# A change to a kernel

A Trainium2 kernel in raw Bass. Each change is traced through the code before it is run; then its result is given, and at the end why.

## The inputs

From the reference program:

~~~python
D_MODEL = 1024
BATCH = 1
SEQ = 256
DEPTH = 1
N_MEM = 256
D_MIX = D_MODEL
DN_HEADS = 4
DN_HEAD_DIM = 128
DN_WIDTH = DN_HEADS * DN_HEAD_DIM
CONV_WIDTH = 4
CHUNK = 64
S5_WIDTH = D_MIX - DN_WIDTH
S5_CH_PER_GROUP = 16
S5_GROUPS = S5_WIDTH // S5_CH_PER_GROUP
S5_STATE = 64
X_HEADS = 4
X_HEAD_DIM = D_MODEL // X_HEADS
D_FF = -(-8 * D_MODEL // (3 * 256)) * 256
EPS = 1e-6
OFF_Q = 0
OFF_K = OFF_Q + DN_WIDTH
OFF_V = OFF_K + DN_WIDTH
OFF_Z = OFF_V + DN_WIDTH
OFF_A = OFF_Z + DN_WIDTH
OFF_B = OFF_A + DN_HEADS
OFF_U = OFF_B + DN_HEADS
D_IN = OFF_U + S5_WIDTH
DEPTH_2 = 2
HEAD_DIM = 64
N_HEADS = D_MODEL // HEAD_DIM
N_SB_HEADS = N_HEADS // 2
N_MOBA_HEADS = N_HEADS - N_SB_HEADS
N_FOX_HEADS = N_HEADS
Q_BLOCK = 128
MOBA_BLOCK = 256
MOBA_TOPK = 3
ROPE_THETA = 10000.0
MEM_LEN = 256
XA_HEADS = 4
XA_HEAD_DIM = 64
XA_DIM = XA_HEADS * XA_HEAD_DIM
D_FF_2 = 2816
CONV_WIDTH_2 = 3
RMS_EPS = 1e-6
NEG_INF = -1e9
N_EVEN = (DEPTH_2 + 1) // 2
N_ODD = DEPTH_2 // 2
def setup_inputs(seed=0):
    out = dict(first_inputs(seed))
    for name, value in second_inputs(seed + 1).items():
        if name != "x":
            out[name + "_2"] = value
    return out
def setup_inputs(seed=0):
    import zlib
    import numpy as np
    out = dict(_drawn_inputs(seed))
    spreads = {}
    factors = {'norm_mix_g': 3.097,
     'dn_norm_g': 4.849,
     's5_a_re': 8.0,
     's5_a_im': 3.014,
     's5_b_re': 4.348,
     's5_b_im': 4.272,
     's5_c_re': 4.276,
     's5_c_im': 4.274,
     's5_log_dt': 3.15,
     's5_b_glu': 8.0,
     'norm_x_g': 8.0,
     'norm_mem_g': 8.0,
     'norm_ffn_g': 3.123,
     'norm_mix_g_2': 3.486,
     'norm_xa_g_2': 8.0,
     'norm_mem_g_2': 8.0,
     'norm_ffn_g_2': 2.951,
     'ffn_conv_b_2': 2.914,
     'final_norm_g_2': 2.791}
    for name, (base, spread) in spreads.items():
        noise = np.random.default_rng([zlib.crc32(name.encode()), seed]).standard_normal(out[name].shape)
        drawn = base * np.exp(spread * noise) if base else spread * noise
        out[name] = __import__('jax').numpy.asarray(drawn.astype(out[name].dtype))
    for name, factor in factors.items():
        out[name] = (out[name] * factor).astype(out[name].dtype)
    return out
~~~

## The kernel

This version passes the check below. Parts that the changes do not touch are left out, as marked.

~~~python
from contextlib import ExitStack
import numpy as np
import concourse.bass as bass
from concourse import mybir
P = 128
T = 256
D = 1024
KD = D // P
TT = T // P
F32, F32R, BF16, I32 = mybir.dt.float32, mybir.dt.float32r, mybir.dt.bfloat16, mybir.dt.int32
ACT = mybir.ActivationFunctionType
ALU = mybir.AluOpType
AX = mybir.AxisListType
EPS = 1e-6
NF = 22
# ... lines 16 to 21 left out
LINEARS = [
    ("w_in", "fm", 8, 21), ("m_k1", "fm", 8, 2), ("m_v1", "tok", 8, 2), ("m_k0", "fm", 8, 2), ("m_v0", "tok", 8, 2),
    ("x_v", "tok", 8, 8), ("x_k", "fm", 8, 8), ("glu", "fm", 4, 4), ("w_out", "fm", 8, 8), ("x_q", "fm", 8, 8), ("x_o", "fm", 8, 8), ("ffn0", "ffn", 8, NF),
    ("ab_q", "fm", 8, 8), ("ab_k", "fm", 8, 8), ("ab_v", "tok", 8, 8), ("ab_o", "fm", 8, 8),
    ("m_q0", "fm", 8, 2), ("m_o0", "fm", 2, 8), ("ffn1", "ffn", 8, NF),
    ("fox_q", "fm", 8, 8), ("fox_k", "fm", 8, 8), ("fox_f", "fm", 8, 1), ("fox_v", "tok", 8, 8), ("fox_o", "fm", 8, 8),
    ("m_q1", "fm", 8, 2), ("m_o1", "fm", 2, 8), ("ffn2", "ffn", 8, NF),
]
FIRST, _n = {}, 0
for _name, _kind, _k, _m in LINEARS:
    FIRST[_name] = _n
    _n += 3 * NF if _kind == "ffn" else _k * _m // 8
SLOTS = _n
SHAPE = {name: (k, m) for name, _, k, m in LINEARS}
KIND = {name: kind for name, kind, _, _ in LINEARS}
STEPS = [(name, j) for name in ("w_in", "m_k1", "m_v1", "m_k0", "m_v0", "x_v", "x_k")
# ... lines 38 to 53 left out
PAR, _n = {}, 0
for _name, _w in [("g_mix", 8), ("g_x", 8), ("g_mem", 8), ("g_ffn", 8), ("g_fin", 8), ("g2_mix0", 8), ("g2_mix1", 8),
# ... lines 56 to 60 left out
    PAR[_name] = _n
    _n += _w
PAR_COLS = _n
CON, _n = {}, 0
for _name, _w in [("ident", P), ("ones_d", P), ("ones_h", P), ("mask_le", P), ("levels", 7 * P),
                  ("n_tri", P), ("n_ones", P), ("trow", T),
                  ("inv_freq", 1), ("eps", 1), ("one", 1), ("half_pi", 1)]:
    CON[_name] = _n
    _n += _w
CON_COLS = _n
# ... lines 71 to 109 left out
    def inc(self, label, *events, by=1):
        sem = self.sem(label)
        self.counts[label] += by
        for e in events:
            assert e not in self.events, e
            self.events[e] = (label, self.counts[label])
        return sem, by
# ... lines 117 to 123 left out
def lo_on_pool(s):
    if s < FIRST["glu"]:
        return s % 2 == 1 and s > 2
    for name in ("ffn0", "ffn1", "ffn2"):
        if FIRST[name] <= s < FIRST[name] + 3 * NF:
            return (s - FIRST[name]) % 3 == 2
    return s % 3 == 2
def build(nc, io, known):
    with ExitStack() as ctx:
        sig = Signals(nc, ctx, known)
        inc, at, last = sig.inc, sig.at, sig.last
        def sb(name, shape, dt=F32):
            return ctx.enter_context(nc.sbuf_tensor(name, shape, dt))
        RAW = sb("w_raw", [P, RAW_SLOTS, 1024])
        WHI = sb("w_hi", [P, SPLIT_SLOTS, 1024], F32R)
        WLO = sb("w_lo", [P, SPLIT_SLOTS, 1024], F32R)
        H = sb("h", [P, KD, T])
        AH, AL = sb("a_hi", [P, KD, T], F32R), sb("a_lo", [P, KD, T], F32R)
        BH, BL = sb("b_hi", [P, KD, T], F32R), sb("b_lo", [P, KD, T], F32R)
        K1, V1 = sb("k1", [P, KD, T]), sb("v1", [P, TT, D])
        KM, VM = sb("k_mem2", [P, 2, 2, T]), sb("v_mem2", [P, 2, TT, T])
        PARS, CONS = sb("pars", [P, PAR_COLS]), sb("cons", [P, CON_COLS])
        BFC = sb("bf_consts", [P, 2, P], BF16)
        FOX_SEL = sb("fox_selector", [P, 16], BF16)
        R, MR1, MR2 = (sb(n, [P, T])[:] for n in ("rstd", "mem_rstd1", "mem_rstd2"))
        RC = sb("rstd_cols", [P, 3, TT])
        SQ = sb("squares", [P, 2, T])
        HG = sb("gained", [P, 2, T])
        SMALL = sb("small", [P, 512])
        ARENA_COLS = 18944
        ARENA = sb("arena", [P, ARENA_COLS])
        PS = ctx.enter_context(nc.psum_tensor("banks", [P, 8, 512], F32))
        bank = [PS[:, i, :] for i in range(8)]
# ... lines 157 to 167 left out
        def con(name, w=None, at_=0, rows=slice(0, P)):
            c = CON[name] + at_
            return CONS[rows, c:c + w]
        ident = con("ident", P)
        eps_c, one_c, half_pi_c = con("eps", 1), con("one", 1), con("half_pi", 1)
        def sel(h, lo, n, w=P):
# ... lines 174 to 179 stand in the diff
        Z = area(3072, 4, T)
        U = area(4096, 4, T)
        XS = area(5120, 2, T)
        ER, EI = area(5632, 2, T), area(6144, 2, T)
        VR, VI, TR, TI = (area(6656 + 512 * i, 2, T) for i in range(4))
        TABLES = [(ER, EI)] + [tuple(K1[:, 2 * i:2 * i + 2, :] for i in (0, 1))]
# ... lines 186 to 202 left out
        GATE = sb("gates", [P, 2, T])
        SS = GATE[:, 0, :]
# ... lines 205 to 220 left out
        def _(sp):
            sp.dma_start(PARS[:], io["pars"]).then_inc(*inc("pars_landed", "pars", by=16))
            sp.dma_start(H[:], io["x"]).then_inc(*inc("x_landed", "x", by=16))
            for s in range(SLOTS):
# ... lines 225 to 234 left out
                if s == FIRST["ffn0"] + 8:
                    sp.wait_ge(*at(("h", "f0", 0)))
# ... lines 237 to 248 left out
        def _(pe):
            mm, tp = nc.tensor.matmul, nc.tensor.transpose
            acc = [0]
            def acc_take(n=1):
                t0 = acc[0]
                acc[0] += n
                for t in range(t0, t0 + n):
                    if t >= 2:
                        pe.wait_ge(*at(("acc", t - 2)))
                return t0
# ... lines 259 to 271 left out
            def fm(name, m, x, x_ready, sums=None):
                K = SHAPE[name][0]
                t = acc_take()
                out = bank[t % 2][:, 0:T]
                for k in range(K):
                    b = m * K + k
                    s = FIRST[name] + b // 8
                    if b % 8 == 0:
                        slot_ready(s)
                    if m == 0:
                        if sums:
                            sums(k)
                        pe.wait_ge(*at(x_ready(k)))
                    ins = three(out, blocks(s, b % 8), pair(x, k), k == 0, k == K - 1)
                    ev = ([("slot", s)] if b % 8 == 7 else []) + ([(name, m)] if k == K - 1 else [])
                    if ev:
                        ins.then_inc(*inc("product_done", *ev))
            def tok_slot(name, j, x, x_ready):
                K, M = SHAPE[name]
                w = min(M, 4)
                s = FIRST[name] + j
# ... lines 293 to 311 stand in the diff
            def mean_square(tag, m, out=None):
                pe.wait_ge(*at(("sq", tag, m)))
                ins = mm(bank[2][:, 0:T] if out is None else out, con("ones_d", P), SQ[:, sq_slot(tag, m), :],
                         start=m == 0 and tag != "mem1", stop=m == KD - 1,
                         skip_group_check=tag in ("mem1", "mem2"))
                ins.then_inc(*inc("sums_done", ("sum", tag, m)))
            def rstd_cols(tag, src, b=bank[2]):
                pe.wait_ge(*at(("r", tag)))
# ... lines 320 to 326 stand in the diff
            def s5_turn():
                pe.wait_ge(*at("s5_bb"))
                for c in range(2):
                    for g in range(4):
                        ins = tp(bank[3 + c][:, g * P:(g + 1) * P],
                                 (VR, VI)[c].rearrange("p a b -> p (a b)")[:, g * P:(g + 1) * P], ident)
# ... lines 333 to 440 left out
            for s, (name, j) in enumerate(STEPS):
                x, ready = {"w_in": (A, "x"), "m_k1": (B, "mem2b"), "m_v1": (B, "mem2b"), "m_k0": (A, "mem2a"),
                            "m_v0": (A, "mem2a"), "x_v": (B, "mem1"), "x_k": (B, "mem1")}[name]
# ... lines 444 to 448 left out
                if s == 0:
                    pe.wait_ge(*at("cons"))
                    fm(name, j, x, lambda k: ("a_lo", ready, k), lambda k: mean_square("x", k))
                else:
                    (fm if KIND[name] == "fm" else tok_slot)(name, j, x, lambda k: ("a_lo", ready, k))
# ... lines 454 to 476 left out
            glu = lambda m: fm("glu", m, A, lambda k: ("glu_lo", "glu", k))
# ... lines 478 to 510 left out
                mm(b[:, h * P:(h + 1) * P], VN[:, 2 * h + 1, :], AT[:, 2 * h + 1, :], start=True, stop=False)
                ins = mm(b[:, h * P:(h + 1) * P], S1[:, h, :], QG[:, h, :], start=False, stop=True)
            ins.then_inc(*inc("delta_pe", ("o", 1)))
            glu(3)
            for i in range(4):
                pe.wait_ge(*at(("o_sq", i)))
# ... lines 517 to 527 stand in the diff
                        h = i
                        s = scores_bank(h)
                        if h >= 4:
                            pe.wait_ge(*at(("exp", tag, h - 4)))
                        if h == 0:
                            for e in attention_inputs(tag):
                                pe.wait_ge(*at(e))
                        for tt in range(TT):
                            keys = (tt + 1) * P if causal else T
                            out = s[:, tt * T:tt * T + keys]
                            parts = head_parts(h, dims)
                            for n, (rows, tile) in enumerate(parts):
                                ins = mm(out, q[rows, tile, tt * P:(tt + 1) * P], k[rows, tile, 0:keys],
                                         start=n == 0, stop=n == len(parts) - 1 and not causal and not bias)
                            if bias:
                                pick = FOX_SEL[0:96, h:h + 1]
                                mm(out, CB[0:96, 0, tt * P:(tt + 1) * P], pick.to_broadcast([96, keys]),
                                   start=False, stop=False)
                                mm(out, pick.to_broadcast([96, P]), CB[0:96, 1, 0:keys], start=False, stop=False)
                            if causal:
                                ins = mm(s[:, tt * T + tt * P:tt * T + tt * P + P], BFC[:, 0, :], BFC[:, 1, :],
# ... lines 549 to 553 left out
                    if 2 <= i < heads + 2:
# ... lines 555 to 558 left out
                        for tt in range(TT):
                            for kt in range(tt + 1 if causal else TT):
                                ins = tp(bank[4 + h % 2][:, kt * T + tt * P:kt * T + tt * P + P],
                                         PROB[:, h % 2, tt, kt * P:(kt + 1) * P], ident)
                        ins.then_inc(*inc("turned_done", ("tp", tag, h)))
            def values(tag, h, dims, v, causal, ready, probs):
                pe.wait_ge(*at(ready))
                grp = h // 2 if dims == 64 else h
                if dims == 256 or h % 2 == 0:
                    if grp >= 2:
                        pe.wait_ge(*at(("o_free", tag, grp - 2)))
                    elif tag == "moba":
                        pe.wait_ge(*at(("o_free", "sb", grp + 2)))
                o = bank[6 + grp % 2]
                for dt in range(max(1, dims // P)):
                    for kt in range(TT):
                        lo_t = kt * P if causal else 0
                        c = h * dims + dt * P
                        out = o[64 * (h % 2):64 * (h % 2) + 64, lo_t:T] if dims == 64 else \
                            o[:, dt * T + lo_t:(dt + 1) * T]
                        ins = mm(out, v[:, kt, c:c + min(dims, P)], probs(h, kt)[:, lo_t:T],
# ... lines 580 to 588 stand in the diff
                    if f < NF:
                        for g in range(2):
                            t = acc_take()
                            out = bank[t % 2][:, 0:T]
# ... lines 593 to 598 stand in the diff
                            s += 1
                    if f:
                        slot_ready(s)
                        pe.wait_ge(*at(("act_lo", tag, f - 1)))
                        for m in range(KD):
                            ins = three(bank[4 + m // 2][:, m % 2 * T:m % 2 * T + T], blocks(s, m),
                                        pair(B, (f - 1) % 3), f == 1 and m % 2 == 0, f == NF, check=True)
                            if f == NF and m % 2 and m < KD - 1:
                                ins.then_inc(*inc("product_done", (name, "bank", m // 2)))
                        ins.then_inc(*inc("product_done", ("slot", s), (name, "down", f - 1),
                                                      *([(name, "bank", 3)] if f == NF else [])))
                        s += 1
            ffn("ffn0", "f0")
# ... lines 612 to 621 left out
            for name in ("ab_q", "ab_k"):
                for m in range(KD):
                    fm(name, m, A, lambda k: ("a_lo", "mx0", k), sums_mx0 if name == "ab_q" else None)
# ... lines 625 to 628 left out
            tok("ab_v", A, lambda k: ("a_lo", "mx0", k))
            for i in range(8 + 3):
                if i < 8:
# ... lines 632 to 635 left out
                    if h == 0:
                        for e in attention_inputs("sb"):
# ... lines 638 to 640 left out
                    mm(s[:, T:T + P], KF[rows, tile, P:T], QF[rows, tile, P:T], start=False, stop=True,
                       skip_group_check=True).then_inc(*inc("scores_done", ("s", "sb", h)))
                if i >= 3:
                    values("sb", i - 3, 64, VF, True, ("sb_a", i - 3),
                           lambda h, kt: SBA[:, h % 3, 0:T] if kt == 0 else SBA[:, h % 3, P:384])
                if 1 <= i <= 8:
                    h = i - 1
                    s = scores_bank(h)
                    pe.wait_ge(*at(("sb_sp", h)))
                    M = SBM[:, h % 2, :]
                    mm(s[:, 0:T], con("n_tri", P), M[:, 0:T], start=False, stop=True, skip_group_check=True)
                    mm(s[:, P:T], con("n_ones", P), M[:, T:T + P], start=False, stop=True, skip_group_check=True)
# ... lines 653 to 663 stand in the diff
                    fm(name, m, A, lambda k: ("a_lo", "mx1", k),
                       (lambda k: mean_square("mx1", k)) if name == "fox_q" else None)
            fm("fox_f", 0, A, lambda k: ("a_lo", "mx1", k))
# ... lines 667 to 677 stand in the diff
        @block.scalar
        def _(act):
            do = nc.scalar.activation
            done = [0]
            def ahead(s):
                while done[0] <= min(s + SPLIT_SLOTS - 1, SLOTS - 1):
                    n = done[0]
                    act.wait_ge(*at(("w_raw", n)))
                    if n >= SPLIT_SLOTS:
                        act.wait_ge(*at(("slot", n - SPLIT_SLOTS)))
                    do(WHI[:, n % SPLIT_SLOTS, :], RAW[:, n % RAW_SLOTS, :], ACT.Copy).then_inc(
                        *inc("w_hi_made", ("w_hi", n)))
                    done[0] += 1
# ... lines 691 to 694 left out
            def square(tag, m, src, ready, scale=1.0):
# ... lines 696 to 698 left out
                dst = SS if m == 0 and tag in SUMMED else SQ[:, sq_slot(tag, m), :]
                do(dst, src, ACT.Square, scale=scale).then_inc(*inc("squares", ("sq", tag, m)))
            def hi(tag, m, x, src, ready, after=None, key="a_hi"):
# ... lines 702 to 704 left out
                do(x[0][:, m, :], src, ACT.Copy).then_inc(*inc("input_hi", (key, tag, m)))
            def rstd(tag, dst, src=None, scale=1.0, rows=slice(0, P)):
                act.wait_ge(*at(("sum", tag, KD - 1)))
                do(dst, bank[2][:, 0:T] if src is None else src, ACT.Ln, bias=eps_c).then_inc(*inc("rstd", ("r_ln", tag)))
                act.wait_ge(*at(("r_ln", tag)))
                do(dst, dst, ACT.Exp, scale=-0.5).then_inc(*inc("rstd", ("r", tag)))
# ... lines 711 to 713 left out
            def s5_trig():
                act.wait_ge(*at("s5_turns"))
                do(SMALL[:, 96:112], SMALL[:, 80:96], ACT.Abs).then_inc(*inc("s5_act", "s5_abs"))
                do(SMALL[:, 112:128], SMALL[:, 80:96], ACT.Sin, scale=SIN_2PI)
                do(SMALL[:, 144:160], SMALL[:, 80:96], ACT.Sin, scale=SIN_2PI / 2)
                act.wait_ge(*at("s5_abs"))
                do(SMALL[:, 128:144], SMALL[:, 96:112], ACT.Sin, scale=-SIN_2PI, bias=par("half_pi")).then_inc(
# ... lines 721 to 727 left out
            for m in range(KD):
                square("x", m, H[:, m, :], "x")
                hi("x", m, A, HG[:, m % 2, :], ("hg", "x", m))
                if m == 1:
                    ahead(-2)
                    act.wait_ge(*at("cons"))
            ahead(-1)
            ln_exp()
            rstd("x", R)
            ahead(0)
            silu_set()
            act.wait_ge(*at("c_im"))
            do(CIM, CIM, ACT.Copy, scale=-1.0).then_inc(*inc("s5_act", "s5_cneg"))
            def s5_tables(n):
# ... lines 742 to 745 left out
                do(ei_, TR, ACT.Sin, scale=SIN_2PI).then_inc(*inc("s5_act", ("s5_ei", n)))
                do(er_, TR, ACT.Abs).then_inc(*inc("s5_act", ("s5_eabs", n)))
                act.wait_ge(*at(("s5_eabs", n)))
                do(er_, er_, ACT.Sin, scale=-SIN_2PI, bias=half_pi_c).then_inc(*inc("s5_act", ("s5_e", n)))
            def conv_first(c):
                act.wait_ge(*at(("xs", c)))
                do(QKV[:, c, :], XS[:, c % 2, :], ACT.Copy, scale=par("conv_w", 36 + c)).then_inc(
                    *inc("conv_act", ("tap3", c)))
            def conv_silu(c):
                act.wait_ge(*at(("conv", c)))
                do(QKV[:, c, :], QKV[:, c, :], ACT.Silu).then_inc(*inc("conv_act", ("qkv", c)))
            def tok_out(name, nh, dst, i):
# ... lines 758 to 766 stand in the diff
                act.wait_ge(*at(("rc", tag)))
                for j in range(K * M // 8):
                    ahead(FIRST[name] + j)
                    if j % per == per - 1:
                        tok_out(name, j // per, dst, i)
# ... lines 772 to 778 left out
            def delta_l2_norm(i):
# ... lines 780 to 782 left out
                do(RN, turn[("l2", i)][0].rearrange("p (a b) -> p a b", a=2), ACT.Ln, bias=eps_c, scale=-1.0).then_inc(
                    *inc("delta_act", ("free", ("l2", i))))
                act.wait_ge(*last("delta_act"))
                do(RN, RN, ACT.Exp, scale=-0.5).then_inc(*inc("delta_act", ("rn", i)))
            def delta_gate_rows():
# ... lines 788 to 791 left out
                do(SMALL[0:4, 160:416], SMALL[0:4, 160:416], ACT.Exp, scale=-1.0).then_inc(*inc("delta_act"))
# ... lines 793 to 805 left out
            def delta_ys(l):
                for half in range(2):
                    b = turn[("y", l, half)][0].rearrange("p (a b) -> p a b", a=4)
                    act.wait_ge(*at(("y", l, half)))
                    do(YB[:, 4 * half:4 * half + 4, :], b, ACT.Copy).then_inc(
                        *inc("delta_act", ("ys", l, half), ("free", ("y", l, half))))
            def delta_rhs():
                for half in range(2):
# ... lines 814 to 816 left out
                    for i in range(4):
                        h, c = 2 * half + i // 2, i % 2
                        ins = do(RHS[:, 2 * h + c, :], b[:, i * P:(i + 1) * P], ACT.Copy,
                                 scale=SMALL[:, 420 + 8 * c + 4 + h:420 + 8 * c + 5 + h])
                    ins.then_inc(*inc("delta_act", ("rhs", half), ("free", ("vt", half))))
                act.wait_ge(*at("kt"))
                for h in range(4):
                    ins = do(KDEC[:, h, :], turn["kt"][0][:, h * P:(h + 1) * P], ACT.Copy,
                             scale=SMALL[:, 436 + h:437 + h])
                ins.then_inc(*inc("delta_act", "kdec", ("free", "kt")))
            for s, (name, j) in enumerate(STEPS):
                ahead(s)
# ... lines 829 to 838 left out
                if s in MEM2B_AT:
                    m = MEM2B_AT[s]
                    hi("mem2b", m, B, HG[:, m % 2, :], ("hg", "mem2b", m))
# ... lines 842 to 846 left out
                for m in MEM2A_AT.get(s, ()):
                    hi("mem2a", m, A, HG[:, m % 2, :], ("hg", "mem2a", m), after=("slot", FIRST["w_in"] + 20))
                for m in MEM1_AT.get(s, ()):
                    hi("mem1", m, B, HG[:, m % 2, :], ("hg", "mem1", m), after=("slot", FIRST["m_v1"] + 1))
# ... lines 851 to 864 left out
                if name in ("m_v0", "m_v1") and j == 1:
                    act.wait_ge(*at(("rc", "mem2")))
                    tok_out(name, 0, VM[:, int(name[3]), :, :], 2)
                if name == "x_v" and j % 4 == 3:
                    act.wait_ge(*at(("rc", "mem1")))
                    tok_out(name, j // 4, V1, 1)
# ... lines 871 to 879 left out
                if 40 <= s < 44:
                    m = s - 40
                    hi("glu", m, A, YS[:, m, :], "gelu", after=("slot", FIRST["m_v0"] + 1), key="glu_hi")
            def glu_out(m):
                ahead(FIRST["glu"] + m // 2)
                act.wait_ge(*at(("glu", m)))
                t = ACC_OF["glu"] + m
                do(SG[:, m, :], bank[t % 2][:, 0:T], ACT.Sigmoid,
                   bias=par("b_glu", m)).then_inc(*inc("delta_act", ("sg", m), ("acc", t)))
            def delta_on(i):
# ... lines 890 to 895 left out
                do(ORN[:, i % 2, :], ORN[:, i % 2, :], ACT.Exp, scale=-0.5).then_inc(*inc("delta_act", ("orn", i)))
            glu_out(0)
            act.wait_ge(*at("s1"))
            do(S1, turn["s1"][0].rearrange("p (a b) -> p a b", a=4), ACT.Copy).then_inc(
                *inc("delta_act", "s1s", ("free", "s1")))
            glu_out(1)
            for c in range(2):
# ... lines 903 to 905 left out
                do(OT[:, :, c * P:(c + 1) * P], turn[("o", c)][0].rearrange("p (a b) -> p a b", a=4),
                   ACT.Copy).then_inc(*inc("delta_act", ("ot", c), ("free", ("o", c))))
# ... lines 908 to 917 left out
            for m in range(4):
                hi("mix", 4 + m, B, YS[:, m, :], ("y_g", m), after=("slot", FIRST["x_k"] + 7), key="mix_hi")
            for m in range(4):
                hi("mix", m, B, OT[:, m, :], ("o_n2", m), key="mix_hi")
            def residual(name, tag):
                K, M = SHAPE[name]
                for m in range(KD):
                    ahead(FIRST[name] + (m * K + K - 1) // 8)
                    square(tag, m, H[:, m, :], ("h", tag, m))
                    hi(tag, m, A, HG[:, m % 2, :], ("hg", tag, m))
                ln_exp()
                rstd(tag, R)
            def plain(name, K=8):
                for s in range(FIRST[name], FIRST[name] + K * SHAPE[name][1] // 8):
                    ahead(s)
            def attention(tag, heads, dims, causal, out0=0):
                ln_exp()
                for i in range(heads + 4):
                    if i >= 4:
                        values_hi(tag, i - 4, dims, out0)
                    if i < heads:
# ... lines 939 to 942 left out
                        for tt in range(TT):
                            keys = (tt + 1) * P if causal else T
                            o = 448 + 8 * (h % 2)
                            do(PROB[:, h % 2, tt, 0:keys], scores_bank(h)[:, tt * T:tt * T + keys], ACT.Exp,
                               bias=SMALL[:, o + tt:o + tt + 1], accum_out=SMALL[:, o + 2 + tt:o + 3 + tt]).then_inc(
                                *inc("exp_done", *([("exp", tag, h)] if tt == TT - 1 else [])))
                    if 2 <= i < heads + 2:
# ... lines 950 to 954 left out
                        if causal:
                            do(PROBT[:, h % 2, 0, :], b[:, 0:T], ACT.Copy)
                            ins = do(PROBT[:, h % 2, 1, P:T], b[:, T + P:2 * T], ACT.Copy)
                        else:
                            ins = do(PROBT[:, h % 2, :, :], b[:, :].rearrange("p (a b) -> p a b", a=2), ACT.Copy)
                        ins.then_inc(*inc("probs_turned", ("pt", tag, h)))
            def values_hi(tag, h, dims, out0):
# ... lines 962 to 967 left out
                do(BH[:, out0 + grp * n:out0 + (grp + 1) * n, :], src, ACT.Copy).then_inc(
                    *inc("values_hi", ("o_hi", tag, grp)))
            residual("w_out", "xa")
            plain("x_q")
            attention("xa", 4, 256, False)
            residual("x_o", "f0")
            def ffn(name, tag, tag_next, conv=None):
                silu_set()
                s = FIRST[name]
                for f in range(NF + 1):
                    if f < NF:
                        for g in range(2):
                            ahead(s)
                            s += 1
                            if conv is not None:
# ... lines 983 to 985 left out
                                do(FC[:, 2 * (f % 2) + g, :], FS[:, 2 * (f % 3) + g, :], ACT.Identity,
                                   scale=par(f"cw{conv}", 88 + g * NF + f), bias=par(f"cb{conv}", g * NF + f)).then_inc(
# ... lines 988 to 991 left out
                    if f:
                        ahead(s)
                        s += 1
                    if f < NF:
# ... lines 996 to 998 left out
                        do(BH[:, f % 3, :], FA[:, f % 2, :], ACT.Copy).then_inc(*inc("ffn_act_hi", ("act_hi", tag, f)))
                for m in range(KD):
# ... lines 1001 to 1005 left out
                    if tag_next != "fin2":
                        hi(tag_next, m, A, HG[:, m % 2, :], ("hg", tag_next, m))
                ln_exp()
                rstd("fin1" if tag_next == "mx0" else tag_next, MR1 if tag_next == "mx0" else R)
            ffn("ffn0", "f0", "mx0")
# ... lines 1011 to 1013 left out
            do(MR2, MR2, ACT.Exp, scale=-0.5).then_inc(*inc("rstd", "mx0_second"))
# ... lines 1015 to 1018 left out
            do(COS, COS, ACT.Sin, scale=-1.0, bias=half_pi_c).then_inc(*inc("rope_act", "cos"))
# ... lines 1020 to 1023 left out
            for i in range(8 + 4):
# ... lines 1025 to 1028 left out
                if i < 8:
                    h = i
                    act.wait_ge(*at(("s", "sb", h)))
                    if h >= 3:
                        act.wait_ge(*at(("o", "sb", h - 3)))
# ... lines 1034 to 1036 left out
                    do(a, a, ACT.Exp, scale=-1.0).then_inc(*inc("sb_act"))
                    act.wait_ge(*last("sb_act"))
                    do(a, a, ACT.Ln, bias=one_c).then_inc(*inc("sb_act", ("sb_ln", h)))
                if i >= 4:
                    values_hi("sb", i - 4, 64, 0)
            attention("moba", 8, 64, True, 4)
            residual("ab_o", "xa0")
            plain("m_q0")
            attention("xa0", 4, 64, False)
            residual("m_o0", "f1")
            ffn("ffn1", "f1", "mx1", conv=0)
# ... lines 1048 to 1053 stand in the diff
            do(CK[0:96, :], CK[0:96, :], ACT.Exp, scale=-1.0).then_inc(*inc("rope_act"))
            act.wait_ge(*last("rope_act"))
            do(CK[0:96, :], CK[0:96, :], ACT.Ln, bias=one_c[0:96, :]).then_inc(*inc("rope_act", "fox_ln"))
            tok_all("fox_v", VF, "mx1", 0)
            attention("fox", 16, 64, True)
            residual("fox_o", "xa1")
            plain("m_q1")
            attention("xa1", 4, 64, False)
            residual("m_o1", "f2")
            ffn("ffn2", "f2", "fin2", conv=1)
        @block.vector
        def _(dve):
            v = nc.vector
            done = [0]
            def ahead(s):
                while done[0] <= min(s + SPLIT_SLOTS - 1, SLOTS - 1):
                    n = done[0]
                    if not lo_on_pool(n):
                        dve.wait_ge(*at(("w_hi", n)))
                        v.tensor_tensor(WLO[:, n % SPLIT_SLOTS, :], RAW[:, n % RAW_SLOTS, :],
                                        WHI[:, n % SPLIT_SLOTS, :].bitcast(F32), ALU.subtract).then_inc(
                            *inc("w_lo_made", ("w_lo", n)))
                    done[0] += 1
# ... lines 1077 to 1086 left out
            def lo(tag, m, x, src, key=("a_hi", "a_lo")):
# ... lines 1088 to 1100 left out
            for m in range(KD + 1):
                if m < KD:
                    gain("x", m, H[:, m, :], "g_mix", "x")
                if m:
                    lo("x", m - 1, A, HG[:, (m - 1) % 2, :])
                if m == 2:
                    ahead(-2)
            ahead(0)
# ... lines 1109 to 1158 left out
            def w_in_out(m):
                dve.wait_ge(*at(("w_in", m)))
                t = ACC_OF["w_in"] + m
                if m < 4:
                    dst, ev = U[:, m, :], ("u", m)
                elif m < 16:
                    dst, ev = XS[:, m % 2, :], ("xs", m - 4)
                elif m < 20:
                    dst, ev = Z[:, m - 16, :], ("z", m - 16)
                if 6 <= m < 16:
                    dve.wait_ge(*at(("conv", m - 6)))
                if m < 20:
                    v.tensor_tensor(dst, acc_bank(t), R[:], ALU.mult).then_inc(*inc("w_in_out", ev, ("acc", t)))
                else:
                    v.tensor_tensor(GATE[0:4, 0, :], acc_bank(t)[0:4, :], R[0:4, :], ALU.mult)
                    v.tensor_tensor(GATE[32:36, 1, :], acc_bank(t)[32:36, :], R[32:36, :], ALU.mult).then_inc(
                        *inc("w_in_out", "ab", ("acc", t)))
            def cols(tag, i, b=bank[2]):
                dve.wait_ge(*at(("rc_ps", tag)))
                v.tensor_copy(RC[:, i, :], b[:, T:T + 64].rearrange("p (a b) -> p a b", a=2)[:, :, 0]).then_inc(
                    *inc("rstd_cols", ("rc", tag)))
            def scaled(name, m, dst, r, scale=1.0):
                t = ACC_OF[name] + m
                dve.wait_ge(*at((name, m)))
                v.scalar_tensor_tensor(dst, acc_bank(t), scale, r, ALU.mult, ALU.mult).then_inc(
                    *inc("scaled_out", (name, "scaled", m), ("acc", t)))
            def tok_slots(name):
                for s in range(FIRST[name], FIRST[name] + SHAPE[name][0] * SHAPE[name][1] // 8):
                    ahead(s)
# ... lines 1188 to 1279 left out
            for s, (name, j) in enumerate(STEPS):
                ahead(s)
                if s in MEM2B_AT:
                    input_part("mem2b", MEM2B_AT[s], B, MEM2, "g2_mem1")
                if s - 1 in MEM2B_AT and MEM2B_AT[s - 1] == KD - 1:
                    input_part("mem2b", KD, B, MEM2, "g2_mem1")
                for m in MEM2A_AT.get(s, ()):
                    input_part("mem2a", m, A, MEM2, "g2_mem0")
                    if m == KD - 1:
                        input_part("mem2a", KD, A, MEM2, "g2_mem0")
                for m in MEM1_AT.get(s, ()):
                    input_part("mem1", m, B, MEM1, "g_mem")
                    if m == KD - 1:
                        input_part("mem1", KD, B, MEM1, "g_mem")
# ... lines 1294 to 1334 left out
                if 40 <= s < 44:
                    lo("glu", s - 40, A, YS[:, s - 40, :], ("glu_hi", "glu_lo"))
            even = lambda a, c: a.rearrange("p (h c) n -> p h c n", c=2)[:, :, c, :]
            ahead(FIRST["glu"])
# ... lines 1339 to 1350 left out
            ahead(FIRST["glu"] + 1)
# ... lines 1352 to 1366 left out
            for m in range(4):
                lo("mix", 4 + m, B, YS[:, m, :], ("mix_hi", "mix_lo"))
            for m in range(4):
                lo("mix", m, B, OT[:, m, :], ("mix_hi", "mix_lo"))
# ... lines 1371 to 1377 left out
            def residual(name, tag, g):
                K, M = SHAPE[name]
                for m in range(KD):
                    ahead(FIRST[name] + (m * K + K - 1) // 8)
                    t = ACC_OF[name] + m
                    dve.wait_ge(*at((name, m)))
                    step(v.tensor_tensor(H[:, m, :], H[:, m, :], acc_bank(t), ALU.add),
                         ("h", tag, m), ("acc", t), label="h_made")
                    gain(tag, m, H[:, m, :], g)
                    if m:
                        square_sum(tag, m - 1)
                        lo(tag, m - 1, A, HG[:, (m - 1) % 2, :])
                square_sum(tag, KD - 1)
                lo(tag, KD - 1, A, HG[:, (KD - 1) % 2, :])
            def attention(tag, heads, dims, causal, out0=0):
                for i in range(heads + 5):
# ... lines 1394 to 1406 left out
                    if 1 <= i <= heads:
# ... lines 1408 to 1411 left out
                        for tt in range(TT):
                            keys = (tt + 1) * P if causal else T
                            ins = v.tensor_scalar(PROB[:, h % 2, tt, 0:keys], PROB[:, h % 2, tt, 0:keys],
                                                  SMALL[:, o + 4 + tt:o + 5 + tt], None, ALU.mult)
# ... lines 1416 to 1418 left out
            def values_lo(tag, h, dims, out0):
# ... lines 1420 to 1426 left out
                v.tensor_tensor(BL[:, s, :], src, BH[:, s, :].bitcast(F32), ALU.subtract).then_inc(
                    *inc("values_lo", ("o_free", tag, grp), *[("att_in", tag, grp * n + j) for j in range(n)]))
            def plain(name, dst, r_tag, scale=1.0):
                for m in range(SHAPE[name][1]):
                    ahead(FIRST[name] + m)
                    if m == 0:
                        dve.wait_ge(*at(("r", r_tag)))
                    scaled(name, m, dst[:, m, :], R[:], scale)
            residual("w_out", "xa", "g_x")
            plain("x_q", QF, "xa", 1.0 / 16)
            attention("xa", 4, 256, False)
            residual("x_o", "f0", "g_ffn")
            def ffn(name, tag, tag_next, g_next, conv=None):
                s = FIRST[name]
                t = ACC_OF[name]
                dve.wait_ge(*at(("r", tag)))
                for f in range(NF + 1):
                    if f < NF:
                        for g in range(2):
                            ahead(s)
# ... lines 1447 to 1451 left out
                            v.tensor_tensor(x, acc_bank(t), R[:], ALU.mult).then_inc(
                                *inc("ffn_scaled", ("fs", tag, f, g), ("acc", t)))
                            t += 1
                            if conv is not None:
                                c = FC[:, 2 * (f % 2) + g, :]
                                dve.wait_ge(*at(("fc", tag, f, g)))
                                step(v.scalar_tensor_tensor(c[:, 1:T], x[:, 0:T - 1], par(f"cw{conv}", 44 + g * NF + f),
                                                            c[:, 1:T], ALU.mult, ALU.add), label="ffn_conv")
                                v.scalar_tensor_tensor(c[:, 2:T], x[:, 0:T - 2], par(f"cw{conv}", g * NF + f),
# ... lines 1461 to 1473 left out
                    if f:
                        ahead(s)
                        s += 1
                    if f < NF:
# ... lines 1478 to 1480 left out
                for m in range(KD):
# ... lines 1482 to 1485 left out
                    if g_next:
                        gain(tag_next, m, H[:, m, :], g_next)
                        if m:
                            lo(tag_next, m - 1, A, HG[:, (m - 1) % 2, :])
                if g_next:
                    lo(tag_next, KD - 1, A, HG[:, (KD - 1) % 2, :])
            ffn("ffn0", "f0", "mx0", "g_both")
# ... lines 1493 to 1514 left out
            for name, dst, scale in (("ab_q", QF, 0.125), ("ab_k", KF, 1.0)):
                for m in range(KD):
                    ahead(FIRST[name] + m)
                    scaled(name, m, dst[:, m, :], R[:], scale)
# ... lines 1519 to 1527 left out
            for i in range(8 + 5):
# ... lines 1529 to 1542 left out
                if i >= 5:
                    values_lo("sb", i - 5, 64, 0)
            attention("moba", 8, 64, True, 4)
            residual("ab_o", "xa0", "g2_xa0")
            plain("m_q0", QF, "xa0", 0.125)
            attention("xa0", 4, 64, False)
            residual("m_o0", "f1", "g2_ffn0")
            ffn("ffn1", "f1", "mx1", "g2_mix1", conv=0)
            plain("fox_q", QF, "mx1", 0.125)
            plain("fox_k", KF, "mx1")
            ahead(FIRST["fox_f"])
            dve.wait_ge(*at(("fox_f", 0)))
# ... lines 1555 to 1560 stand in the diff
                                      ALU.mult, ALU.add), "fox_cq")
            for i in range(3):
                r = slice(32 * i, 32 * i + 32)
                v.tensor_copy(FOX_SEL[r, :], CONS[r, CON["ident"] + 32 * i:CON["ident"] + 32 * i + 16])
            step(v.tensor_copy(CB[0:96, 0, :], CQ[0:96, :]))
            step(v.tensor_tensor(CQ[0:96, :], CQ[0:96, :], CB[0:96, 0, :], ALU.subtract))
# ... lines 1567 to 1572 left out
            tok_slots("fox_v")
            attention("fox", 16, 64, True)
            residual("fox_o", "xa1", "g2_xa1")
            plain("m_q1", QF, "xa1", 0.125)
            attention("xa1", 4, 64, False)
            residual("m_o1", "f2", "g2_ffn1")
            ffn("ffn2", "f2", "fin2", None, conv=1)
# ... lines 1580 to 1697 left out
def attention_inputs(tag):
    if tag == "xa":
        return [("x_q", "scaled", 7), ("x_k", "scaled", 7), ("x_v", "out", 1, 1)]
    if tag in ("xa0", "xa1"):
        l = tag[2]
        return [(f"m_q{l}", "scaled", 1), (f"m_k{l}", "scaled", 1), (f"m_v{l}", "out", 0, 1)]
    if tag == "sb":
        return [("ab_q", "scaled", 7), ("ab_k", "scaled", 7), ("ab_v", "out", 1, 1)]
    if tag == "moba":
        return [("roped", ("ab_q", 7)), ("roped", ("ab_k", 7)), "bf_mask"]
    return [("fox_q", "scaled", 7), ("fox_k", "scaled", 7), ("fox_v", "out", 1, 1), "fox_c", "bf_mask"]
def prev_rope(name, m):
    return (name, m - 1) if m > 4 else ("ab_q", 7)
# ... lines 1711 to 1717 stand in the diff
sq_before, hg_before = {}, {}
_seq = [("x", m) for m in range(KD)] + [(t, m) for m in range(KD) for t in ("mem2", "mem1")]
for _tag in ("xa", "f0", "mx0", "xa0", "f1", "mx1", "xa1", "f2", "fin2"):
    _seq += [(t, m) for m in range(KD) for t in (("fin1", "mx0") if _tag == "mx0" else (_tag,))]
_reader = {}
for _t, _m in _seq:
    _sum = ("sum", _t, KD - 1 if _t in SUMMED else _m)
    if (_t, _m) == ("xa", 0):
        _reader.update({0: ("on", 2), 1: ("on", 3)})
    _buf = "summed" if _t in SUMMED and _m == 0 else sq_slot(_t, _m)
    if _buf in _reader:
        sq_before["sq_used", _t, _m] = _reader[_buf]
    _reader[_buf] = _sum if _t not in SUMMED or _m == 0 else ("ssq", _t, _m)
_tags = ["x", "mem2b", "mem2a", "mem1", "xa", "f0", "mx0", "xa0", "f1", "mx1", "xa1", "f2"]
_seq = [(t, m) for t in _tags for m in range(KD)]
for _i, (_t, _m) in enumerate(_seq):
    if _i >= 2:
        hg_before["hg_used", _t, _m] = ("a_lo", *_seq[_i - 2])
# ... lines 1736 to 1742 left out
def ffn_blocks(gate, up, down):
    g, u = (fm_blocks(w).reshape(NF, KD, P, P) for w in (gate, up))
    d = down.reshape(NF, P, KD, P).transpose(0, 2, 1, 3)
    out = []
    for f in range(NF + 1):
        if f < NF:
# ... lines 1749 to 1752 left out
def kernel(**inputs):
# ... lines 1754 to 1760 left out
    fox = a["fox_w_in_2"][0]
    fox_f = np.zeros((D, P), np.float32)
    for i in range(3):
        fox_f[:, 32 * i:32 * i + 16] = fox[:, 3 * D:]
    abw, kv, up = a["ab_w_in_2"][0], a["xa_w_kv_2"], a["ffn_w_up_2"]
    parts = [
# ... lines 1767 to 1769 left out
        fm_blocks(a["s5_w_glu"][0]), fm_blocks(a["w_out"][0]), fm_blocks(a["w_xq"][0]), fm_blocks(a["w_xo"][0]),
# ... lines 1771 to 1773 left out
        ffn_blocks(up[0][:, 0:NF * P], up[0][:, NF * P:], a["ffn_w_down_2"][0]),
        fm_blocks(fox[:, 0:D]), fm_blocks(fox[:, D:2 * D]), fm_blocks(fox_f), tok_blocks(fox[:, 2 * D:3 * D]),
        fm_blocks(a["fox_w_out_2"][0]), fm_blocks(a["xa_w_q_2"][1]), fm_blocks(a["xa_w_out_2"][1]),
        ffn_blocks(up[1][:, 0:NF * P], up[1][:, NF * P:], a["ffn_w_down_2"][1]),
# ... lines 1778 to 1828 left out
~~~

## The check

Each version is built for the chip and then run in the instruction-level simulator with its race detector on. The run must end, and the outputs must be finite and agree with the reference within bounds. A version can fail by a data race, a semaphore race, a deadlock, NaN or inf, wrong values, a read of memory that it has not written, or a refusal by the build. The simulator fills memory that was never written with NaN and refuses most reads of bytes that still belong to an earlier tile.

## Change 1, to the kernel above

~~~diff
--- before.py
+++ after.py
@@ -174,6 +174,10 @@
             return CONS[lo:lo + n, CON["ident"] + lo + h:CON["ident"] + lo + h + 1].to_broadcast([n, w])
         def scores_bank(h):
             return bank[(2, 3, 0, 1)[h % 4]]
+        def tok_bank(name, nh, tt):
+            if nh and name != "x_v":
+                return bank[6 + tt]
+            return bank[(ACC_OF[name] + 2 * nh + tt) % 2]
         A = (AH, AL)
         B = (BH, BL)
         QKV = area(0, 12, T)
@@ -293,19 +297,18 @@
                 slot_ready(s)
                 for b in range(8 * j // w, 8 * (j + 1) // w):
                     nh, k = b // K, b % K
-                    if k == 0:
-                        tok_t[0] = acc_take(2)
+                    if k == 0 and (nh == 0 or name == "x_v"):
+                        acc_take(2)
                     if nh == 0:
                         pe.wait_ge(*at(x_ready(k)))
                     for tt in range(TT):
-                        out = bank[(tok_t[0] + tt) % 2][:, 0:w * P]
+                        out = tok_bank(name, nh, tt)[:, 0:w * P]
                         ins = three(out, blocks(s, b * w % 8, w), pair(x, k, slice(tt * P, tt * P + P)),
                                     k == 0, k == K - 1, weights_move=True)
                         ev = ([("slot", s)] if b * w % 8 + w == 8 and tt == TT - 1 else [])
                         ev += [(name, nh, tt)] if k == K - 1 else []
                         if ev:
                             ins.then_inc(*inc("product_done", *ev))
-            tok_t = [0]
             def tok(name, x, x_ready):
                 for j in range(SHAPE[name][0] * SHAPE[name][1] // 8):
                     tok_slot(name, j, x, x_ready)
@@ -320,7 +323,9 @@
                 for tt in range(TT):
                     ins = tp(b[:, T + 32 * tt:T + 32 * tt + 32], src[0:32, tt * P:tt * P + P], ident[0:32, 0:32])
                 ins.then_inc(*inc("sums_done", ("rc_ps", tag)))
-            def whole_mean_square(tag):
+            def whole_mean_square(tag, k):
+                if k < KD - 1:
+                    return
                 pe.wait_ge(*at(("ssq", tag, KD - 1)))
                 mm(bank[2][:, 0:T], con("ones_d", P), SS, start=True, stop=True).then_inc(
                     *inc("sums_done", ("sum", tag, KD - 1)))
@@ -517,11 +522,10 @@
                 b = take(("on", i))
                 mm(b[:, 0:T], con("ones_h", P), SQ[:, i % 2, :], start=True, stop=True).then_inc(
                     *inc("delta_pe", ("on", i)))
-            def residual(name, x, x_ready, tag):
+            def residual(name, x, x_ready):
                 for m in range(KD):
                     fm(name, m, x, x_ready)
-                whole_mean_square(tag)
-            residual("w_out", B, lambda k: ("mix_lo", "mix", k), "xa")
+            residual("w_out", B, lambda k: ("mix_lo", "mix", k))
             def attention(tag, heads, dims, q, k, v, causal, bias=False):
                 for i in range(heads + 3):
                     if i < heads:
@@ -580,9 +584,9 @@
                                  start=kt == 0, stop=kt == TT - 1)
                 ins.then_inc(*inc("values_done", ("o", tag, h)))
             for m in range(KD):
-                fm("x_q", m, A, lambda k: ("a_lo", "xa", k))
+                fm("x_q", m, A, lambda k: ("a_lo", "xa", k), lambda k: whole_mean_square("xa", k))
             attention("xa", 4, 256, QF, K1, V1, False)
-            residual("x_o", B, lambda k: ("att_in", "xa", k), "f0")
+            residual("x_o", B, lambda k: ("att_in", "xa", k))
             def ffn(name, tag):
                 s = FIRST[name]
                 for f in range(NF + 1):
@@ -593,6 +597,7 @@
                             slot_ready(s)
                             for k in range(KD):
                                 if f == 0 and g == 0:
+                                    whole_mean_square(tag, k)
                                     pe.wait_ge(*at(("a_lo", tag, k)))
                                 ins = three(out, blocks(s, k), pair(A, k), k == 0, k == KD - 1)
                             ins.then_inc(*inc("product_done", ("slot", s), (name, f, g)))
@@ -653,11 +658,11 @@
                     mm(s[:, T:T + P], con("n_tri", P), M[:, T:T + P], start=False, stop=True,
                        skip_group_check=True).then_inc(*inc("turned_done", ("sb_cum", h)))
             attention("moba", 8, 64, QF[:, 4:8, :], KF[:, 4:8, :], VF[:, :, 512:1024], True)
-            residual("ab_o", B, lambda k: ("att_in", "sb" if k < 4 else "moba", k % 4), "xa0")
+            residual("ab_o", B, lambda k: ("att_in", "sb" if k < 4 else "moba", k % 4))
             for m in range(2):
-                fm("m_q0", m, A, lambda k: ("a_lo", "xa0", k))
+                fm("m_q0", m, A, lambda k: ("a_lo", "xa0", k), lambda k: whole_mean_square("xa0", k))
             attention("xa0", 4, 64, QF, KM[:, 0, :, :], VM[:, 0, :, :], False)
-            residual("m_o0", B, lambda k: ("att_in", "xa0", k), "f1")
+            residual("m_o0", B, lambda k: ("att_in", "xa0", k))
             ffn("ffn1", "f1")
             for name in ("fox_q", "fox_k"):
                 for m in range(KD):
@@ -667,11 +672,11 @@
             rstd_cols("mx1", R)
             tok("fox_v", A, lambda k: ("a_lo", "mx1", k))
             attention("fox", 16, 64, QF, KF, VF, True, bias=True)
-            residual("fox_o", B, lambda k: ("att_in", "fox", k), "xa1")
+            residual("fox_o", B, lambda k: ("att_in", "fox", k))
             for m in range(2):
-                fm("m_q1", m, A, lambda k: ("a_lo", "xa1", k))
+                fm("m_q1", m, A, lambda k: ("a_lo", "xa1", k), lambda k: whole_mean_square("xa1", k))
             attention("xa1", 4, 64, QF, KM[:, 1, :, :], VM[:, 1, :, :], False)
-            residual("m_o1", B, lambda k: ("att_in", "xa1", k), "f2")
+            residual("m_o1", B, lambda k: ("att_in", "xa1", k))
             ffn("ffn2", "f2")
             for m in range(KD):
                 mean_square("fin2", m)
@@ -758,9 +763,9 @@
                 w = min(SHAPE[name][1], 4) * P
                 for tt in range(TT):
                     act.wait_ge(*at((name, nh, tt)))
-                    t = ACC_OF[name] + 2 * nh + tt
-                    do(dst[:, tt, nh * w:(nh + 1) * w], bank[t % 2][:, 0:w], ACT.Copy, scale=RC[:, i, tt:tt + 1]).then_inc(
-                        *inc("tok_out", (name, "out", nh, tt), ("acc", t)))
+                    freed = [("acc", ACC_OF[name] + 2 * nh + tt)] if nh == 0 or name == "x_v" else []
+                    do(dst[:, tt, nh * w:(nh + 1) * w], tok_bank(name, nh, tt)[:, 0:w], ACT.Copy,
+                       scale=RC[:, i, tt:tt + 1]).then_inc(*inc("tok_out", (name, "out", nh, tt), *freed))
             def tok_all(name, dst, tag, i):
                 K, M = SHAPE[name]
                 per = K * min(M, 4) // 8
@@ -1048,6 +1053,8 @@
             plain("fox_q")
             plain("fox_k")
             plain("fox_f")
+            for s in range(2):
+                ahead(FIRST["fox_v"] + s)
             act.wait_ge(*at("fox_x"))
             do(CK[0:96, :], CQ[0:96, :], ACT.Abs).then_inc(*inc("rope_act"))
             act.wait_ge(*last("rope_act"))
@@ -1555,6 +1562,8 @@
             step(v.tensor_tensor(CQ[0:96, :], acc_bank(ACC_OF["fox_f"])[0:96, :], R[0:96, :], ALU.mult),
                  ("acc", ACC_OF["fox_f"]))
             step(v.tensor_scalar(CQ[0:96, :], CQ[0:96, :], par("fox_b", rows=slice(0, 96)), None, ALU.add), "fox_x")
+            for s in range(2):
+                ahead(FIRST["fox_v"] + s)
             dve.wait_ge(*at("fox_ln"))
             step(v.scalar_tensor_tensor(CK[0:96, :], CQ[0:96, :], 0.0, CK[0:96, :], ALU.min, ALU.subtract))
             step(v.tensor_tensor_scan(CQ[0:96, :], one_c[0:96, :].to_broadcast([96, T]), CK[0:96, :], 0.0,
@@ -1711,7 +1720,7 @@
 ACC_OF, _n = {}, 0
 for _name, _kind, _k, _m in LINEARS:
     ACC_OF[_name] = _n
-    _n += max(2, _m // 2) if _kind == "tok" else 2 * NF if _kind == "ffn" else _m
+    _n += 4 if _name == "x_v" else 2 if _kind == "tok" else 2 * NF if _kind == "ffn" else _m
 def sq_slot(tag, m):
     return {"mem2": 0, "mem1": 1, "fin1": 0, "mx0": 1}.get(tag, m % 2)
 SUMMED = ("xa", "f0", "xa0", "f1", "xa1", "f2")
~~~

### Trace

1. Hunks in order.
 - `tok_bank` is new: second halves of `ab_v` and `fox_v` go to banks 6 and 7.
 - `tok_slot` takes accumulator turns only for `nh == 0` or `x_v`, and `tok_t` goes.
 - `whole_mean_square(tag, k)` returns early for k < 7; it writes bank 2.
 - `residual` on PE loses its tag and its closing sum.
 - `x_q`, `m_q0`, `m_q1` and `ffn` call the sum inside their first product.
 - `tok_out` reads `tok_bank` and frees an "acc" event only for acc turns.
 - ACT and DVE both run `ahead(FIRST["fox_v"] + s)`, s = 0, 1, ACT before it waits for "fox_x" and DVE after it has signalled "fox_x", before it waits for "fox_ln".
 - `ACC_OF` gives 4 to `x_v` and 2 to the other token products.

2. Turn counting. `x_v` (M = 8, w = 4) has nh = 0, 1 and takes 2 + 2 = 4. `m_v0` and `m_v1` have M = 2, w = 2, b = 0..7, so nh = 0 only and 2 turns. `ab_v` and `fox_v` take 2 at nh = 0. The table gives 4, 2 and 2, so `acc[0]` and `ACC_OF` stay equal, and later bank parity is unchanged. For `x_v`, `bank[(ACC_OF + 2*nh + tt) % 2]` is what `(tok_t[0] + tt) % 2` was. Nothing printed waits for an "acc" number that has lost its increment: `ab_o` m = 0 and 1 wait for `ab_v`'s two turns, both signalled by `tok_out`.

3. Are banks 6 and 7 free when `ab_v` nh = 1 first writes them? The earlier printed user is `ffn0`, whose down products fill `bank[4 + m // 2]`, banks 4 to 7. The DVE reads that drain them are among the lines left out. The loop shows `gain(tag_next, m, H[:, m, :], ...)` and then `lo`, so each ("a_lo", "mx0", m) follows the H it derives from. PE waits ("a_lo", "mx0", k) for k = 0..7 in `ab_q` m = 0, before `ab_v`. The last of these implies H[7], which takes bank 7. `ffn1` with "mx1" before `fox_q` has the same shape. Lines 612-621 and 625-628 are left out; the printed default for sums and turned columns is bank 2. The banks are free by the a_lo waits.

4. Can a later writer reach banks 6 and 7 before ACT has read them? `values` for "sb" and "fox" waits for no `o_free` while grp < 2. The guard has to be earlier: at h == 0 PE waits every `attention_inputs(tag)` event, and both lists contain `("ab_v", "out", 1, 1)` or `("fox_v", "out", 1, 1)`. That increment is the last `tok_out` on ACT, after tt = 0 of bank 6. The Trainium skill's PSUM page says ScalarE is strict FIFO, and the increment sits on the reading instruction. The same wait covers banks 0 and 1, which scores reuse at h = 2 and 3.

5. Does ACT collide with PE inside the product? For nh = 0, tt = 0 the event falls at k = 7, and PE then writes bank 1, 6 or 7 while ACT reads bank 0. For nh = 1, tt = 0 ACT reads bank 6 while PE finishes bank 7. Each pair is in different banks, and the Trainium skill's PSUM page places collisions per bank and quadrant. The first k of each half has start = (k == 0), so old bits and data do not enter the sum.

6. The moved sum and a possible cycle. ACT in `residual` ends in `rstd(tag, R)`, which waits ("sum", tag, 7). PE now issues that only after k = 0..6 of the next product, which needs the next linear's first slot. Is that slot made before ACT blocks? For `w_out` the last call is `ahead(FIRST + 63 // 8)` = FIRST + 7, which makes slots up to FIRST + 7 + SPLIT_SLOTS - 1. The next slot is FIRST + 8, which needs SPLIT_SLOTS >= 2. The constant's line is left out, but `ahead(-2)` followed by `ahead(-1)` and `ahead(0)` is meaningful only for at least 3. For `m_o0` the last is FIRST + 15 // 8 = FIRST + 1 of two slots, so the next is covered too. DVE's residual uses the same expression before it waits for "r".

7. Which engine makes those low parts? FIRST values: `w_out` 47, `x_q` 55, `ffn0` 71, `ab_q` 137, `m_q0` 169, `ffn1` 173, `fox_v` 256, `m_q1` 272, `ffn2` 276. 55 % 3 = 1 and 169 % 3 = 1, so DVE; the ffn starts have remainder 0, so DVE. 272 % 3 = 2, so the Pool makes it. The Pool's body is left out; the printed condition it needs is w_hi 272, which ACT makes ahead of its block.

8. Remaining waits of the moved sum. PE at k = 7 waits ("ssq", tag, 7), which DVE signals before `lo(tag, 7)`; at k < 7 PE waits a_lo k, made by DVE from ACT's `hi`, all ahead of `rstd` on ACT. `acc_take` needs the previous linear's m = 6, freed by DVE in its residual. No edge returns to "r". All six `SUMMED` tags get one call: xa, f0, xa0, f1, xa1, f2, each with k = 7 once, since m == 0 or f == g == 0.

9. Memory of the moved sum. It writes bank 2 with `start=True` while the open group is in bank 0 or 1, so no bits of that group are cleared. Scores at h = 0 write bank 2 after ("x_q", "scaled", 7), which needs R and therefore ACT's Ln of bank 2. `SS` is next overwritten by a `square` at m = 0, whose `sq_before` entry is the previous ("sum", tag, 7), still signalled on `sums_done` by PE alone.

10. The fox aheads. ACT after `plain("fox_f")` has made up to 255 + S - 1 (S for SPLIT_SLOTS); `ahead(257)` goes to 256 + S and 257 + S - 1, waiting at most for slot 256. Slot 256 needs PE's `fox_v` j = 0, whose `acc_take(2)` waits for `fox_k` m = 7 and for `fox_f`. The latter is signalled by DVE's first CQ step, before "fox_x" and before any wait on "fox_ln". Low part 256 belongs to DVE (256 % 3 = 1) and is made no later than `ahead(255)`. DVE's new `ahead(257)` waits for w_hi that ACT makes before it waits "fox_x". The two loops cannot block each other. Both are monotone through `done[0]`, so the later `tok_slots` and `tok_all` skip what is made.

11. Weighing. The riskiest new access is `fox_v`/`ab_v` half 1 in banks 6 and 7; the a_lo waits close it in front and the (…, "out", 1, 1) waits close it behind. The moved sum rests on SPLIT_SLOTS of at least 2 and on an unprinted Pool body for slot 272. No printed line leads to a failure, so a clean run is the forecast, with some doubt for the left-out users of the banks.

Verdict before the run: it passes the check (chance of passing: 87 in 100).

### Result

The version passed the check.

## Why change 1 passed

A near version deadlocked:

~~~text
DeadlockException: Deadlock detected!
simulate(): machine quiescent with 29 timeline(s) still parked — deadlock:
  core 0 I-13250: parked on SemWait { wait: SyncWait { sync_type: semaphore, id: 135, ant_name: Some("rstd_cols"), wait_mode: sem_ge_imm, wait_value: Some(4), wait_reg: None }, receive_overhead_ns: 4 }
  core 0 I-16553: parked on SemWait { wait: SyncWait { sync_type: semaphore, id: 121, ant_name: Some("w_hi_made"), wait_mode: sem_ge_imm, wait_value: Some(260), wait_reg: None }, receive_overhead_ns: 7 }
[cut]
~~~

From that version to this one (the hunks that bear on the fault; 5 others are left out):

~~~diff
--- before.py
+++ after.py
@@ -1059,5 +1054,6 @@
             plain("fox_k")
             plain("fox_f")
-            ahead(FIRST["fox_v"])
+            for s in range(2):
+                ahead(FIRST["fox_v"] + s)
             act.wait_ge(*at("fox_x"))
             do(CK[0:96, :], CQ[0:96, :], ACT.Abs).then_inc(*inc("rope_act"))
@@ -1567,5 +1563,5 @@
                  ("acc", ACC_OF["fox_f"]))
             step(v.tensor_scalar(CQ[0:96, :], CQ[0:96, :], par("fox_b", rows=slice(0, 96)), None, ALU.add), "fox_x")
-            for s in range(3):
+            for s in range(2):
                 ahead(FIRST["fox_v"] + s)
             dve.wait_ge(*at("fox_ln"))
~~~

The change could most easily have broken at the two new loops at the fox gate. DVE's `ahead` waits `("w_hi", n)`, which only ACT makes, and DVE runs it before it goes on to what ACT needs later. Both engines now run `for s in range(2): ahead(FIRST["fox_v"] + s)`. With FIRST["fox_v"] = 256, both stop at index 256 + SPLIT_SLOTS, and ACT makes its part before `act.wait_ge(*at("fox_x"))`. ACT's own loop waits at most for slot 256, and PE can finish that slot because DVE has already freed the `fox_f` turn.

The near version had `ahead(FIRST["fox_v"])` on ACT and `range(3)` on DVE. Each `w_hi` adds one, so `w_hi_made` 260 means n = 259. That fits SPLIT_SLOTS = 3 (inferred; its line is not printed): ACT stopped at 258, while DVE's s = 1 trip already needed 259. ACT went on to `tok_all`, whose `act.wait_ge(*at(("rc", tag)))` is likely the parked `rstd_cols` wait for 4. DVE's copy that raises it is likely in the lines left out behind DVE's loop, so each waited for the other. The rule comes from the code, and the message confirms it.

The trace in hindsight. The forecast was right. Step 10 decided it, with "waits for w_hi that ACT makes before it waits "fox_x"": equal loops give equal reach. Its 256 + S, slot 256 and 256 % 3 = 1 recount correctly.

Step 5 is partly false: "PE then writes bank 1, 6 or 7 while ACT reads bank 0" holds for `fox_v` (ACC_OF 210) but not for `ab_v` (129), where tt = 0 is bank 1 and tt = 1 is bank 0. The banks still differ, so its conclusion stands.

Steps 3, 6 and 7 rested partly on left-out lines: the drains of banks 4 to 7, SPLIT_SLOTS and the Pool body. The pass settles these doubts for the simulator, and the near run's 260 fits SPLIT_SLOTS = 3. The chip was not run.

To carry over. When work that one engine prepares for another is moved ahead of a mutual handshake, compute the last index each loop reaches, and check that the consumer waits for nothing that the producer makes only after a wait of its own which the consumer signals only later.
